# A change to a kernel

A Trainium2 kernel in raw Bass. Each change is traced through the code before it is run; then its result is given, and at the end why.

## The inputs

From the reference program:

~~~python
D_MODEL = 1024
BATCH = 1
SEQ = 256
DEPTH = 2
DEC_BATCH = 8
DEC_SEQ = 1
PAST_LEN = 1024
PAGE_SIZE = 128
N_EVEN = (DEPTH + 1) // 2
N_ODD = DEPTH // 2
MIX_WIDTH = D_MODEL
CONV_CH = MIX_WIDTH // 2
CONV_GROUPS = 8
CONV_W = 3
SGU_CH = MIX_WIDTH // 2
SGU_GROUPS = 4
SGU_GROUP_CH = SGU_CH // SGU_GROUPS
CHUNK = 128
N_HEADS = 16
HEAD_DIM = MIX_WIDTH // N_HEADS
N_KV_HEADS = 4
GROUP = N_HEADS // N_KV_HEADS
ROPE_DIM = HEAD_DIM // 4
ROPE_THETA = 500000.0
IDX_HEADS = 8
IDX_DIM = 64
IDX_ROPE_DIM = IDX_DIM // 4
TOPK_MAX = 256
Q_BLOCK = 64
D_FF = 256 * ((8 * D_MODEL // 3 + 255) // 256)
N_EXPERTS = 8
TOP_K = 2
D_EXPERT = D_MODEL
ALPHA = (2 * DEPTH) ** 0.25
BETA = (8 * DEPTH) ** -0.25
LN_EPS = 1e-5
EVEN_IN = 3 * CONV_CH + 2 * SGU_CH
EVEN_SPLITS = [CONV_CH, 2 * CONV_CH, 3 * CONV_CH, 3 * CONV_CH + SGU_CH]
Q_END = N_HEADS * HEAD_DIM
K_END = Q_END + N_KV_HEADS * HEAD_DIM
V_END = K_END + N_KV_HEADS * HEAD_DIM
QI_END = V_END + IDX_HEADS * IDX_DIM
~~~

The reference program's inputs, by name, type and shape:

~~~text
x_prompt: float32 [1, 256, 1024]
x_sample: float32 [8, 1, 1024]
cache_k: float32 [1, 80, 128, 4, 64]
cache_v: float32 [1, 80, 128, 4, 64]
cache_kidx: float32 [1, 80, 128, 64]
state_conv: float32 [1, 8, 2, 512]
page_table: int32 [8, 8]
ln1_g: float32 [2, 1024]
ln1_b: float32 [2, 1024]
ln2_g: float32 [2, 1024]
ln2_b: float32 [2, 1024]
w_in_even: float32 [1, 1024, 2560]
conv_w: float32 [1, 3, 512]
sgu_ln_g: float32 [1, 512]
sgu_ln_b: float32 [1, 512]
sgu_w: float32 [1, 4, 128, 128]
sgu_b: float32 [1, 4, 128]
w_out_even: float32 [1, 1024, 1024]
ffn_w1: float32 [1, 1024, 2816]
ffn_w3: float32 [1, 1024, 2816]
ffn_w2: float32 [1, 2816, 1024]
w_in_odd: float32 [1, 1024, 2120]
w_out_odd: float32 [1, 1024, 1024]
router_w: float32 [1, 1024, 8]
router_b: float32 [1, 8]
moe_w1: float32 [1, 8, 1024, 1024]
moe_w3: float32 [1, 8, 1024, 1024]
moe_w2: float32 [1, 8, 1024, 1024]
~~~

## The kernel

This version passes the check below. Parts that the changes do not touch are left out, as marked.

~~~python
from contextlib import ExitStack
import numpy as np
import concourse.bass as bass
from concourse import mybir
F32 = mybir.dt.float32
I32 = mybir.dt.int32
U32 = mybir.dt.uint32
ALU = mybir.AluOpType
ACT = mybir.ActivationFunctionType
AX = mybir.AxisListType.X
P = 128
D = 1024
KD = D // P
TP, TS = 256, 8
T = TP + TS
CH = 512
# ... lines 17 to 19 left out
CAP = 96
WIDE = 128
ROUNDS = -(-(TP + TS) // CAP)
MAXP = NE + 6
# ... lines 24 to 32 left out
NSLOT = 6
# ... lines 34 to 37 left out
class Count:
    def __init__(self, sem):
        self.sem, self.base, self.k, self.phase = sem, 0, 0, 0
    def inc(self, ins, by=1):
        ins.then_inc(self.sem, by)
        self.k += by
        return self.base + self.k
    def enter(self, i, per):
        self.start, self.per = self.base + self.k, per
        self.base, self.k, self.phase = self.start + i * per, 0, self.start
    def leave(self, n):
        assert self.k == self.per, (self.k, self.per)
        self.base, self.k = 0, self.start + n * self.per
        self.phase = 0
def build(nc, x_cols, cache_k, cache_v, cache_kidx, state_conv, state_cols, vec_cols, page_table,
# ... lines 53 to 57 left out
    with ctx:
# ... lines 59 to 61 left out
        def sem(name):
            return ctx.enter_context(nc.semaphore(name))
# ... lines 64 to 71 left out
        cache = sb("cache", [P, 2048])
        square = sb("square", [P, 5, P])
# ... lines 74 to 121 left out
        fin = sb("fin", [P, 3, 16])
# ... lines 123 to 127 left out
        before = square[:, 3, :]
        all1 = square[:, 4, :]
        ps = [ctx.enter_context(nc.psum_tensor(f"ps{i}", [P, 512], F32)) for i in range(8)]
# ... lines 131 to 160 left out
        tail = hT[:, 17:22, :].rearrange("p c t -> p (c t)")
# ... lines 162 to 171 left out
        xrow = flat(hT)[:, 0:3072].rearrange("p (t d) -> p t d", t=3)
# ... lines 173 to 182 left out
        lfin = spare[:, 500:516]
        sgate = spare[0:8, 520:584].rearrange("p (k s) -> p k s", k=2)
# ... lines 185 to 188 left out
        olast = flat(yT)[:, 0:CH]
# ... lines 190 to 207 left out
        gbc = [flat(sqT)[:, D * a:D * a + D] for a in range(2)]
        res = scr[:, :].rearrange("p (t k d) -> p t k d", t=3, k=2)
# ... lines 210 to 216 left out
        slab_in = [sem(f"slab_in{s}") for s in range(NSLOT + 1)]
# ... lines 218 to 243 left out
        qw_done = sem("qw_done")
        k_in = [sem(f"k_in{i}") for i in range(2)]
        v_in = [sem(f"v_in{i}") for i in range(2)]
        k_mm = sem("k_mm")
        smax_done, sexp_done = sem("smax_done"), sem("sexp_done")
        spt_done, spt_copied, sv_done, om_done = sem("spt_done"), sem("spt_copied"), sem("sv_done"), sem("om_done")
        so_t, so_done = sem("so_t"), sem("so_done")
# ... lines 251 to 256 stand in the diff
        chosen, counted, passes_ready = sem("chosen"), sem("counted"), sem("passes_ready")
        sel_ready, sel_done, sel_copied = sem("sel_ready"), sem("sel_done"), sem("sel_copied")
        xg_in, rowk_ready, gb_in = sem("xg_in"), sem("rowk_ready"), sem("gb_in")
        list_ready, xq_t, xq_copied = sem("list_ready"), sem("xq_t"), sem("xq_copied")
        k_used, m_used, w13_done, w2_done = sem("k_used"), sem("m_used"), sem("w13_done"), sem("w2_done")
        gated, h_done, h_t, h_copied, o_free = sem("gated"), sem("h_done"), sem("h_t"), sem("h_copied"), sem("o_free")
        res_in = [sem(f"res_in{t}") for t in range(3)]
        zeros_ready, rows_cleared = sem("zeros_ready"), sem("rows_cleared")
        own_ready, sum_done, lpart, lfold = sem("own_ready"), sem("sum_done"), sem("lpart"), sem("lfold")
        fvar, fstd, final_ready = sem("fvar"), sem("fstd"), sem("final_ready")
# ... lines 267 to 278 left out
        G_UP = G_EOUT + KD
# ... lines 280 to 284 left out
        def tiles_at(i):
            return (0, 3, 6, 8, 12, 14, 16)[i] if isinstance(i, int) else 3 * i - 2
        def rows_at(i):
            return CAP * i if isinstance(i, int) and i < 4 else CAP * i + WIDE - CAP
        def home(s, i):
            return (s - (min(i, 3) if isinstance(i, int) else 3)) % (NSLOT + 1)
        def moe_slab(s, i):
            where = slot[home(s, i)][:, :] if home(s, i) < NSLOT else seventh
            if s < 4:
                return where.rearrange("p (k w n) -> p k w n", k=2, w=2)
            return where.rearrange("p (k n) -> p k n", k=4)
# ... lines 296 to 299 left out
        def _(sp):
            last = [None] * NSLOT
            def slot_free(s, value):
                if last[s] is not None:
                    sp.wait_ge(group_done, last[s])
                last[s] = value
            def load(s, dst, src):
                sp.dma_start(dst, src).then_inc(slab_in[s], 16)
            w = w_in_even[0].rearrange(kdim, p=P)
            for n, (s, c) in enumerate(zip(S_EIN, EIN_ORDER)):
# ... lines 310 to 318 left out
                else:
                    if n == 1:
                        sp.wait_ge(first_in, 16)
                    else:
                        sp.wait_ge(slab_in[S_EIN[n - 2]], 16)
# ... lines 324 to 330 left out
            with sp.Fori(0, 2) as i:
                for n, s in enumerate(S_UP):
# ... lines 333 to 335 left out
                    load(s, b, w3[:, :, bass.ds(i * 1280 + n * 256, 256)])
            for n, s in enumerate(S_UP):
                last[s] = G_UP + 20 + 4 * (n + 1)
            slot_free(S_UPLAST, G_DOWN)
            a, b = up_views(S_UPLAST)
            load(S_UPLAST, a, w1[:, :, 2560:2816])
            load(S_UPLAST, b, w3[:, :, 2560:2816])
            w2 = ffn_w2[0].rearrange("(u k p) n -> p u k n", p=P, u=2)
            before = [last[s] for s in S_DOWN]
            with sp.Fori(0, 2) as i:
                for n, s in enumerate(S_DOWN):
                    sp.wait_ge(group_done, before[n] + i * (G_DOWN + 2 * (n // 2 + 1) - before[n]))
                    load(s, slab(s, 11, 256), w2[:, n % 2, :, bass.ds(i * 512 + (n // 2) * 256, 256)])
            for n, s in enumerate(S_DOWN):
                last[s] = G_DOWN + 4 + 2 * (n // 2 + 1)
# ... lines 351 to 357 left out
            load(S_OIN[0], slab(S_OIN[0], KD, 512), w[:, :, 1536:2048])
# ... lines 359 to 361 left out
            load(S_OIN[2], slab(S_OIN[2], KD, 512), w[:, :, 1024:1536])
            for c in range(2):
                slot_free(S_OIN[3 + c], G_OIN + 14 + 4 * c)
                v = slab(S_OIN[3 + c], KD, 512)
                for i in range(4):
                    for a in range(2):
                        src = 512 * c + 256 * a + 64 * i
                        load(S_OIN[3 + c], v[:, :, P * i + 64 * a:P * i + 64 * a + 64], w[:, :, src:src + 64])
# ... lines 370 to 372 left out
            sp.dma_start(tail[:, 0:682], c_tail[:, :]).then_inc(mask_in, 16)
            def load_keys(b):
                sp.dma_start(places[b], k_pages[b].rearrange("p g x -> p (g x)")).then_inc(k_in[b % 2], 16)
            sp.wait_ge(group_done, G_OIN + 4)
            load_keys(0)
            load_keys(2)
            for c, s in enumerate(S_OOUT):
                slot_free(s, G_OOUT + 4 * (c + 1))
                for half in range(2):
                    v = slab(s, KD, 512)[64 * half:64 * half + 64]
                    for j in range(2):
                        src = w_out_odd[0, 512 * j + 256 * half:512 * j + 256 * half + 256, 512 * c:512 * c + 512]
                        load(s, v[:, 4 * j:4 * j + 4, :], src.rearrange("(i d) n -> d i n", d=64))
            def load_expert(s, e, i):
                if s < 4:
                    for w, src in enumerate((moe_w1[0], moe_w3[0])):
# ... lines 389 to 396 stand in the diff
                elif s == 4:
                    sp.wait_ge(m_used, i + 1)
                else:
                    sp.wait_ge(w13_done if s == 3 else w2_done, tiles_at(i + 1))
            sp.wait_ge(z_copied, 2)
            sp.dma_start(conv_p[0, 0], zrow[0:2, :]).then_inc(even_stored, 16)
            sp.dma_start(conv_s[0, :, 1, :], zrow[2:10, :]).then_inc(even_stored, 16)
# ... lines 404 to 420 left out
            sp.dma_start(ki_s[0, :, 0], kit[0:8, 2, :]).then_inc(kv_stored, 16)
            sp.wait_ge(so_done, 1)
            for s in range(4):
                load_expert(s, 0, 0)
            for s in (4, 5):
                slot_free(s, None)
                load_expert(s, 0, 0)
            sp.wait_ge(passes_ready, 1)
            many = sp.value_load(npass[0:1, 0:1], min_val=1, max_val=MAXP - 7)
            sp.wait_ge(list_ready, 1)
            def next_expert(i):
                e = sp.value_load(qlist[0:1, i:i + 1] if isinstance(i, int) else qlist[0:1, bass.ds(i, 1)],
                                  min_val=0, max_val=2 * NE - 1) % NE
                for s in range(NSLOT):
                    if not isinstance(i, int) or i > 3:
                        used(s, i - 1)
                    elif s:
                        used(s - 1, i - 1)
                    elif i > 1:
                        used(5, i - 2)
                    load_expert(s, e, i)
            next_expert(1)
            for i in range(2, 6):
                next_expert(i)
            with sp.Fori(6, many + 7) as i:
# ... lines 446 to 451 stand in the diff
                sp.dma_start(y_s[:, 0, 256 * j:256 * j + 256], ys[32 * j:32 * j + 8, :]).then_inc(y_stored, 16)
            for stored, n in ((even_stored, 3), (state_stored, 1), (kv_stored, 6), (y_stored, 6)):
                sp.wait_ge(stored, 16 * n)
        @block.gpsimd
        def _(pool):
            pool.memset(ones[:], 1.0 / D).then_inc(pool_consts, 1)
            pool.memset(one8[:], 1.0).then_inc(pool_consts, 1)
            pool.iota(iota24[:], pattern=[[0, 3], [1, 8]], base=0, channel_multiplier=0,
                      allow_small_or_imprecise_dtypes=True).then_inc(pool_consts, 1)
            pool.iota(iotac[:], pattern=[[1, CAP]], base=1, channel_multiplier=0,
# ... lines 462 to 473 left out
            pool.affine_select(out=wsT, in_=wsT, pattern=[[0, 4], [1, P]], compare_op=ALU.is_ge, fill=0.0,
                               base=0, channel_multiplier=-1).then_inc(causal_w, 1)
            pool.dma_start(conv_s[0, :, 0, :], str_[1:16:2, :]).then_inc(state_stored, 16)
            pool.wait_ge(slab_in[S_EIN[1]], 16)
# ... lines 478 to 492 left out
            off = lambda a, b: bass.IndirectOffsetOnAxis(ap=idx[:, a, b:b + 1].bitcast(U32), axis=0)
# ... lines 494 to 542 left out
            for a, v in enumerate((ln2_g, ln2_b)):
                pool.dma_start(cache[:, D * a:D * a + D], v[1:2, :].to_broadcast([P, D])).then_inc(gb_in, 16)
            for a, v in enumerate((ln1_g, ln1_b)):
                pool.dma_start(gbc[a], v[1:2, :].to_broadcast([P, D])).then_inc(gb_in, 16)
            pool.wait_ge(rows_cleared, 16)
            pool.wait_ge(rowk_ready, 1)
            for t in range(3):
                m = P if t < 2 else 8
                pool.wait_ge(xhat_done, t + 1)
                for k in range(2):
                    pool.indirect_dma_start(out=r_rows, out_offset=bass.IndirectOffsetOnAxis(
                                                ap=rowk[0:m, t, k:k + 1].bitcast(U32), axis=0),
                                            in_=xrow[0:m, t, :], in_offset=None).then_inc(rows_stored, 16)
            pool.wait_ge(rows_stored, 96)
            pool.dma_start(xg[0:CAP], r_rows[CAP:2 * CAP, :]).then_inc(xg_in, 16)
            pool.dma_start(fold4, c_comb[:, NE:NE + P]).then_inc(gb_in, 16)
            for a, v in enumerate((ln2_g, ln2_b)):
                for j in range(4):
                    pool.dma_start(lgb[32 * j:32 * j + 32, a, :],
                                   v[1:2, 256 * j:256 * j + 256].to_broadcast([32, 256])).then_inc(gb_in, 16)
            def rows_of(i, n):
                return r_rows[rows_at(i):rows_at(i) + n, :] if isinstance(i, int) else r_rows[bass.ds(rows_at(i), n), :]
            def one_pass(i, nt, fetch=CAP):
                pool.wait_ge(xq_t, 2 * i + 4)
                pool.dma_start(xg[0:fetch], rows_of(i + 2, fetch)).then_inc(xg_in, 16)
                pool.wait_ge(o_free, tiles_at(i + 1))
                rows = rows_of(i, 32 * nt).rearrange("(t p) n -> p t n", p=32)
                for j in range(4):
                    pool.dma_start(rows[:, :, 256 * j:256 * j + 256],
                                   orow[32 * j:32 * j + 32, 0:nt]).then_inc(rows_stored, 16)
            one_pass(0, 3, THIN)
            one_pass(1, 3, WIDE)
            one_pass(2, 2, THIN)
            one_pass(3, 4, THIN)
            one_pass(4, 2)
            one_pass(5, 2)
            pool.wait_ge(passes_ready, 1)
            many = pool.value_load(npass[0:1, 0:1], min_val=1, max_val=MAXP - 7)
# ... lines 581 to 594 stand in the diff
            loads = [Count(s) for s in slab_in]
            got = [0]
            def arrived(s, by=16):
                loads[s].k += by
                pe.wait_ge(slab_in[s], loads[s].base + loads[s].k)
            def bank():
                g = done.base + done.k
                if done.phase + done.k >= NB:
                    pe.wait_ge(group_free, g - (NB - 1))
                return ps[(done.phase + done.k) % NB]
            def group(lhs, rhs, n, m=P, ready=None, mid=None):
                out = bank()[0:m, 0:T]
                for k in range(n):
# ... lines 608 to 611 left out
                    mm = pe.matmul(out, lhs(k), rhs(k), start=(k == 0), stop=(k == n - 1))
                done.inc(mm)
# ... lines 614 to 625 left out
            def strips(c, src, ready):
# ... lines 627 to 631 left out
                for a, (v, k) in enumerate(((src, c - 1), (sqT, c - 1), (src, c), (sqT, c))):
# ... lines 633 to 738 left out
            for i in range(2):
                for pair in range(2):
# ... lines 741 to 743 left out
                    for j in range(2):
                        c = 4 * i + 2 * pair + j
                        first = (lambda k: (group_free, G_UP + 2 * k + 2)) if c == 0 else None
# ... lines 747 to 771 left out
            def dots(u):
                t, c0 = u // 2, 2 * (u % 2)
                L = P * (t + 1)
# ... lines 775 to 831 left out
            for i in range(KD):
# ... lines 833 to 853 left out
                if i == 7:
# ... lines 855 to 859 left out
                    pe.transpose(ps[6][0:8, 128:192], hT[0:64, KI, TP:T], square[0:64, 0, 0:64]).then_inc(tok_t, 1)
# ... lines 861 to 881 left out
            def logits(u):
                t, c0 = u // 4, 2 * (u % 4)
                L = P * (t + 1)
# ... lines 885 to 1001 left out
            for t in range(4):
                m = 8 if t == 2 else P
                out = ps[6][0:m, 320 + 8 * t:328 + 8 * t]
                last = min(t, 2)
# ... lines 1006 to 1023 left out
            for u in range(3):
                pe.wait_ge(sel_copied, (1, 1, 2)[u])
# ... lines 1026 to 1030 left out
            many = pe.value_load(npass[0:1, 0:1], min_val=1, max_val=MAXP - 7)
# ... lines 1032 to 1037 left out
            def gate_up(i, nt, cap=None):
                base, cap = tiles_at(i), cap or 32 * nt
                first = isinstance(i, int) and i == 0
                pe.wait_ge(xq_copied, 1 if first else 2 * i + 2)
                for k in range(KD):
                    if first and k == KD // 2:
                        pe.wait_ge(xq_copied, 2)
                    if k % 2 == 0:
                        arrived(home(k // 2, i), 32)
                    for t in range(nt):
                        for j in range(4):
                            mm = pe.matmul(ps[t][32 * j:32 * j + 32, :].rearrange("p (w n) -> p w n", w=2),
                                           xgT[:, cap * k + 32 * t:cap * k + 32 * t + 32],
                                           moe_slab(k // 2, i)[:, k % 2, :, 256 * j:256 * j + 256],
                                           start=(k == 0), stop=(k == KD - 1))
                        if k == KD - 1:
                            mm.then_inc(w13_done, 1)
                    if k in (1, 3, 5):
                        mm.then_inc(k_used, 1)
            def turn_hidden(i, nt, t):
                base = tiles_at(i)
                turned = (3, 7, 3) if nt < 4 else (2, 3, 2, 3)
                pe.wait_ge(h_done, base + (t + 1 if nt < 4 else max(t + 1, 3 + t % 2)))
                if t >= 2:
                    pe.wait_ge(h_copied, base + t - 1)
# ... lines 1063 to 1065 left out
            def one_pass(i, nt, after):
                base = tiles_at(i)
                def down(t, m):
                    if m % 4 == 0:
                        pe.wait_ge(h_copied, base + t + 1)
                    for j in range(4):
                        mm = pe.matmul(ps[4 + t][32 * j:32 * j + 32, 0:256],
                                       hTs[:, t, m % 2, 32 * (m // 2):32 * (m // 2) + 32],
                                       moe_slab(4 + m // 4, i)[:, m % 4, 256 * j:256 * j + 256], start=(m == 0), stop=(m == KD - 1))
                    return mm
                gate_up(i, nt)
                if not isinstance(i, int) or i:
                    pe.wait_ge(o_free, tiles_at(i))
                turn_hidden(i, nt, 0)
                turn_hidden(i, nt, 1)
                pe.wait_ge(xg_in, 16 * (i + 1))
                rows_t(after)
# ... lines 1083 to 1097 stand in the diff
                turn_hidden(i, 2, 0)
                pe.wait_ge(sel_ready, 4)
                for t in range(3):
                    m = P if t < 2 else 8
                    mm = pe.transpose(ps[0][:, P * t:P * t + m], share[0:m, t].rearrange("p h s -> p (h s)"),
                                      square[0:m, 0, 0:m])
                mm.then_inc(sel_done, 1)
                turn_hidden(i, 2, 1)
                def down(m, half):
                    return pe.matmul(ps[4 + half][64 * half:64 * half + 64, :], hTl[:, m % 2, m // 2, :],
                                     moe_slab(4 + m // 4, i)[:, m % 4, 512 * half:512 * half + 512],
                                     start=(m == 0), stop=(m == KD - 1))
                def bank_of(t, half):
                    return ps[2 * t + half][:, :]
                def own_sum(t):
                    for half in range(2):
                        pe.matmul(bank_of(t, half), ident, xrow[:, t, 512 * half:512 * half + 512], start=True, stop=False)
                def last_sum(t):
                    for half in range(2):
                        mm = pe.matmul(bank_of(t, half), shareT[64 * half:64 * half + 64, P * t:P * t + P],
                                       olast[64 * half:64 * half + 64, :],
# ... lines 1119 to 1156 stand in the diff
            one_pass(1, 3, THIN)
            one_pass(2, 2, WIDE)
            one_pass(3, 4, THIN)
            one_pass(4, 2, THIN)
# ... lines 1161 to 1167 stand in the diff
            last_pass(many + 6)
        @block.scalar
        def _(act):
            act.wait_ge(first_in, 16)
            act.dma_start(square[:], c_square.rearrange("a p q -> p a q")).then_inc(consts_in, 16)
            norms, cen = [0], [0]
            def squares(n, src, ready):
# ... lines 1175 to 1177 left out
            def open_norm(raw, scaled, g0, g, b):
                act.mul(scaled[:, :, T], vec[:, g:g + KD], -1.0)
                act.copy(scaled[:, :, T + 1], vec[:, b:b + KD])
                for c in range(KD):
                    act.wait_ge(group_free, g0 + c + 1)
                    act.activation(sqT[:, c, :], raw[:, c, :], ACT.Square).then_inc(sq_done, 1)
                    act.activation(scaled[:, c, 0:T], raw[:, c, :], ACT.Identity,
                                   scale=vec[:, g + c:g + c + 1]).then_inc(rg_done, 1)
            def norm(n, dst, src, g, b, between=None):
                norms[0] += 1
                act.wait_ge(var_done, norms[0])
                act.activation(rstd[:], var[:], ACT.Sqrt, bias=eps[:, 0:1]).then_inc(std_done, 1)
                for c in range(n):
                    cen[0] += 1
                    act.wait_ge(centred, cen[0])
                    act.activation(dst[:, c, :], src[:, c, :], ACT.Identity, scale=vec[:, g + c:g + c + 1],
                                   bias=vec[:, b + c:b + c + 1]).then_inc(x_ready, 1)
                    if between:
                        between(c)
            def silus(m):
                if m < 2:
                    act.wait_ge(fold_done, 2 * m + 1)
                    act.activation(silu[:, m, :], silu[:, m, :], ACT.Silu,
                                   bias=fc[:, 4 * m + 1:4 * m + 2]).then_inc(silu_done, 1)
# ... lines 1202 to 1223 left out
            def bias_qi(i):
                act.wait_ge(fold_done, 4 + i + 1)
                act.activation(hT[:, QI + i, :], hT[:, QI + i, :], ACT.Identity,
                               bias=fc[:, 2 * i + 1:2 * i + 2]).then_inc(biased, 1)
# ... lines 1228 to 1230 left out
            def evac(i, dst):
                act.wait_ge(group_done, G_OIN + i + 1)
                act.copy(dst, ps[(G_OIN + i) % NB][:, 0:T]).then_inc(group_free, 1)
            def relus(u):
                L = P * (u // 2 + 1)
                for half in range(2):
# ... lines 1237 to 1241 left out
                    act.activation(rel[half][:, :, 0:L], src, ACT.Relu, scale=0.125).then_inc(rel_done, 1)
# ... lines 1243 to 1255 left out
            for i in range(KD):
# ... lines 1257 to 1260 left out
                if i == 2:
                    act.wait_ge(sdots_done, 1)
                    for half in range(2):
                        act.activation(relB[:, 512 * half:512 * half + 512], ps[5 + half][:, :], ACT.Relu,
                                       scale=0.125).then_inc(srel_done, 1)
                    act.activation(relB[:, 1024:1040], ps[7][:, 256:272], ACT.Relu, scale=0.125).then_inc(srel_done, 1)
                if i == 3:
                    act.wait_ge(sscore_done, 1)
                    for e in range(2):
                        act.copy(X[:, 512 * e:512 * e + 512], ps[5 + e][:, :]).then_inc(x_copied, 1)
                    act.copy(X[:, 1024:1032], ps[7][:, 272:280]).then_inc(x_copied, 1)
                if i == 6:
                    act.wait_ge(tok_t, 1)
                    for t in range(2):
                        act.copy(ktv[:, t, :], ps[5 + t][:, :]).then_inc(tok_copied, 1)
                if i == 7:
                    act.wait_ge(tok_t, 2)
                    act.copy(kvs[:], ps[5][0:8, :]).then_inc(tok_copied, 1)
                    act.copy(kit[:, 0:2, :], ps[6][:, 0:128].rearrange("p (t d) -> p t d", t=2)).then_inc(tok_copied, 1)
                    act.copy(kit[0:8, 2, :], ps[6][0:8, 128:192]).then_inc(tok_copied, 1)
            def exps(u, half):
                L = P * (u // 4 + 1)
                act.wait_ge(lg_read, 2 * u + half + 1)
                for c in range(2):
                    col = 4 * (u % 4) + 2 * c + half
                    row_ = S[u % 2][:, half, c, 0:L]
                    ins = act.activation(row_, row_, ACT.Exp, bias=stat[:, col:col + 1],
                                         accum_out=stat[:, 16 + col:17 + col])
                ins.then_inc(exp_done, 1)
            def probs_by_key(u, half):
# ... lines 1291 to 1295 left out
                act.copy(PT[v % 3][:, 0:n], ps[6][:, 0:n]).then_inc(pt_copied, 1)
# ... lines 1297 to 1305 left out
            for u in range(8):
# ... lines 1307 to 1314 left out
                if u == 3:
                    act.wait_ge(smax_done, 1)
                    act.activation(SS, SS, ACT.Exp, bias=sst[:, 2:3], accum_out=sst[:, 3:4]).then_inc(sexp_done, 1)
# ... lines 1318 to 1322 left out
                if u == 5:
                    act.wait_ge(spt_done, 2)
                    act.copy(PTs[0:8, 8, :], ps[3][0:8, 0:P]).then_inc(spt_copied, 1)
            heads_out(7)
            act.activation(tstd, eps[:, 0:1].to_broadcast([P, 3]), ACT.Sqrt)
            for c in range(KD):
                if c == KD - 1:
                    act.wait_ge(l_done, 1)
                    act.copy(lsb, ps[6][:, 0:T]).then_inc(l_copied, 1)
# ... lines 1332 to 1334 left out
                act.copy(xrow[0:8, 2, P * c:P * c + P], ps[TURN[c % 3]][0:8, 2 * P:3 * P]).then_inc(xt_copied, 1)
            act.wait_ge(tvar_done, 3)
            act.activation(tstd, mv[:, :, 1], ACT.Sqrt, bias=eps[:, 0:1]).then_inc(tstd_done, 1)
            act.wait_ge(tscale_done, 1)
            act.wait_ge(xt_copied, KD)
            for t in range(3):
                m = P if t < 2 else 8
                act.activation(xrow[0:m, t, :], xrow[0:m, t, :], ACT.Identity, scale=tscale[0:m, t:t + 1],
                               bias=nbias[0:m, t:t + 1]).then_inc(xhat_done, 1)
            for a in range(2):
                act.wait_ge(sel_done, a + 1)
                act.copy(hmid[:, 2 * a:(2, 3)[a], :].rearrange("p u n -> p (u n)"),
                         ps[(3, 7)[a]][:, 0:(512, 256)[a]]).then_inc(sel_copied, 1)
# ... lines 1348 to 1351 left out
            many = act.value_load(npass[0:1, 0:1], min_val=1, max_val=MAXP - 7)
            def silus_of(i, nt):
                base = tiles_at(i)
                for t in range(nt):
                    act.wait_ge(w13_done, base + t + 1)
                    if t >= 2:
                        act.wait_ge(h_done, base + t - 1)
                    act.activation(silug[:, t % 2, :], ps[t][:, 0:256], ACT.Silu).then_inc(gated, 1)
            def one_pass(i, nt):
                base = tiles_at(i)
                turned = (3, 7, 3) if nt < 4 else (2, 3, 2, 3)
                silus_of(i, nt)
                for t in range(nt):
                    act.wait_ge(h_t, base + t + 1)
                    act.copy(hTs[:, t].rearrange("p h q -> p (h q)"), ps[turned[t]][:, 0:256]).then_inc(h_copied, 1)
# ... lines 1367 to 1372 left out
            with act.Fori(6, many + 6) as i:
                one_pass(i, 3)
            silus_of(many + 6, 2)
            act.activation(tstd, eps[:, 0:1].to_broadcast([P, 3]), ACT.Sqrt)
            base = tiles_at(many + 6)
            for t in range(2):
                act.wait_ge(h_t, base + t + 1)
                act.copy(hTl[:, :, :, 32 * t:32 * t + 32],
                         ps[(3, 7)[t]][:, 0:256].rearrange("p (h j s) -> p h j s", h=2, j=4)).then_inc(h_copied, 1)
# ... lines 1382 to 1394 stand in the diff
        def _(dve):
            V = nc.vector
            chain = Count(dchain)
            free = Count(group_free)
            norms = [0]
            def mark(ins):
                return chain.inc(ins)
            def link(ins):
                dve.wait_ge(dchain, chain.inc(ins))
            def filled(ahead=0):
                dve.wait_ge(group_done, free.base + free.k + 1 + ahead)
                return ps[(free.phase + free.k + ahead) % NB]
            def residual(n, out, x):
                for c in range(n):
                    free.inc(V.scalar_tensor_tensor(out=out[:, c, :], in0=x[:, c, :], scalar=ALPHA,
                                                    in1=filled()[:, 0:T], op0=ALU.mult, op1=ALU.add))
            folds, parts = [0], [0]
            def fold_a(i, dst):
                b = filled()
                link(V.tensor_copy(fc[:, 2 * i:2 * i + 2], b[:, T:T + 2]))
                free.inc(V.scalar_tensor_tensor(out=dst, in0=mean[:], scalar=fc[:, 2 * i:2 * i + 1],
# ... lines 1416 to 1423 left out
            def open_norm(src, first, step):
# ... lines 1425 to 1431 left out
                V.tensor_tensor(var[:], ps[5][:, 0:T], var[:], ALU.subtract).then_inc(var_done, 1)
                fold_a(0, first)
                less = lambda c: mark(V.tensor_tensor(src[:, c, :], src[:, c, :], mean[:], ALU.subtract))
                at = [less(0), less(1)]
                dve.wait_ge(std_done, norms[0])
                link(V.reciprocal(rstd[:], rstd[:]))
                fold_b(first)
                for c in range(KD):
                    if c + 2 < KD:
                        at.append(less(c + 2))
                    dve.wait_ge(dchain, at[c])
                    V.tensor_tensor(src[:, c, :], src[:, c, :], rstd[:], ALU.mult).then_inc(centred, 1)
                    step(c)
            def norm(n, src):
                norms[0] += 1
                scale = float(KD // n)
# ... lines 1448 to 1450 left out
                V.scalar_tensor_tensor(out=var[:], in0=ps[5][:, 0:T], scalar=scale, in1=var[:],
                                       op0=ALU.mult, op1=ALU.subtract).then_inc(var_done, 1)
                dve.wait_ge(std_done, norms[0])
                link(V.reciprocal(rstd[:], rstd[:]))
                at = [mark(V.tensor_tensor(src[:, 0, :], src[:, 0, :], mean[:], ALU.subtract))]
                for c in range(n):
                    if c + 1 < n:
                        at.append(mark(V.tensor_tensor(src[:, c + 1, :], src[:, c + 1, :], mean[:], ALU.subtract)))
                    dve.wait_ge(dchain, at[c])
# ... lines 1460 to 1462 left out
            for row in range(4):
                ins = V.memset(strip[32 * row:32 * row + 1, row % 2:row % 2 + 1], 1.0)
            ins.then_inc(strip_ready, 1)
# ... lines 1466 to 1507 left out
            for t in range(2):
                ins = V.tensor_copy(vtok[:, t, :], ps[6 + t][:, :])
            ins.then_inc(vt_copied, 1)
# ... lines 1511 to 1552 left out
            for m in range(2, 20):
                silus.k += 1
                dve.wait_ge(silu_done, silus.base + silus.k)
                hidden(m, hT[:, m, :])
            for m in range(2):
                silus.k += 1
                dve.wait_ge(silu_done, silus.base + silus.k)
# ... lines 1560 to 1598 left out
            def weigh(u):
                t, c0 = u // 2, 2 * (u % 2)
                L = P * (t + 1)
                if u == 0:
                    dve.wait_ge(sc_clear, 2)
                for half in range(2):
                    v = 2 * u + half
                    dve.wait_ge(rel_done, v + 1)
                    for c in range(2):
                        wgt = wit[:, t, 2 * (c0 + c) + half:2 * (c0 + c) + half + 1]
                        ins = V.scalar_tensor_tensor(out=sc[:, t, 0:L], in0=rel[half][:, c, 0:L], scalar=wgt,
# ... lines 1610 to 1612 left out
                    ins.then_inc(rel_used, 1)
                    dve.wait_ge(rel_used, v + 1)
            def select(t, rounds):
                L = P * (t + 1)
# ... lines 1617 to 1671 left out
            for j in range(2):
                q = hT[:, QQ + 4 * j:QQ + 4 * j + 4, TP:T].rearrange("p x b -> p b x")
                for half, rows in ((0, lo), (1, hi)):
                    at = slice(16 + 8 * j + 4 * half, 20 + 8 * j + 4 * half)
                    ins = V.tensor_copy(qw[rows, j, :, at], q[rows])
            ins.then_inc(qw_done, 1)
            def masked_logits(u):
                t = u // 4
                L = P * (t + 1)
# ... lines 1681 to 1693 left out
            def shares(u):
                dve.wait_ge(exp_done, 2 * u + 2)
                col = 4 * (u % 4)
                V.reciprocal(stat[:, 32 + col:36 + col], stat[:, 16 + col:20 + col]).then_inc(rs_done, 1)
# ... lines 1698 to 1749 left out
            for j in range(2):
                ins = V.tensor_copy(yT[:, 4 * j:4 * j + 4, TP:T],
                                    ps[2][:, 32 * j:32 * j + 32].rearrange("p (b g) -> p g b", b=8))
            ins.then_inc(so_done, 1)
            heads(7)
            def part(c):
                dve.wait_ge(xt_copied, c + 1)
                for t in range(3):
                    m = P if t < 2 else 8
                    ins = V.bn_stats(bnp[0:m, t, 6 * c:6 * c + 6], xrow[0:m, t, P * c:P * c + P])
                ins.then_inc(part_read, 1)
# ... lines 1761 to 1790 left out
            V.tensor_tensor(gate[:, 0, :], top[:, :, 1], top[:, :, 0], ALU.subtract).then_inc(route_in, 1)
# ... lines 1792 to 1843 left out
            for k in range(2):
                link(V.tensor_tensor(tmp8b[:], tmp8[:], choice[:, k], ALU.mult))
                link(V.tensor_reduce(out=rowf[:, k, :], in_=tmp8b[:], axis=AX, op=ALU.add))
                ins = V.tensor_copy(rowk[:, :, k], rowf[:, k, :])
            ins.then_inc(rowk_ready, 1)
            def rows_by_channel(banks, base, cap):
                for a in range(2):
                    dve.wait_ge(xq_t, base + a + 1)
                    for c in range(4 * a, 4 * a + 4):
                        ins = V.tensor_scalar(xgT[:, cap * c:cap * c + cap], ps[banks[a]][:, cap * (c % 4):cap * (c % 4) + cap],
                                              vec[:, V_LN1G + 8 + c:V_LN1G + 9 + c], vec[:, V_LN1B + 8 + c:V_LN1B + 9 + c],
                                              ALU.mult, ALU.add)
                    ins.then_inc(xq_copied, 1)
# ... lines 1857 to 1868 left out
            for c in range(KD):
                ins = V.tensor_scalar(xgT[:, CAP * c:CAP * c + CAP].rearrange("p (u s) -> p u s", u=3),
# ... lines 1871 to 1873 left out
                if c % 4 == 3:
                    ins.then_inc(xq_copied, 1)
# ... lines 1876 to 1879 left out
            dve.wait_ge(rows_stored, 96)
            dve.wait_ge(gb_in, 64)
            for a, (op0, op1) in enumerate(((ALU.mult, ALU.mult), (ALU.mult, ALU.add))):
                for t in range(3):
                    m = P if t < 2 else 8
                    mine, wide_ = xrow[0:m, t, :], gbc[a][0:m]
# ... lines 1886 to 1888 left out
            def one_pass(i, nt, after):
                base = tiles_at(i)
                for t in range(nt):
                    dve.wait_ge(gated, base + t + 1)
                    V.tensor_tensor(hmid[:, t, :], silug[:, t % 2, :], ps[t][:, 256:512], ALU.mult).then_inc(h_done, 1)
                rows_by_channel((0, 1), 2 * i + 2, after)
                dve.wait_ge(rows_stored, 96 + 64 * i)
                for t in range(nt):
                    dve.wait_ge(w2_done, base + t + 1)
                    V.tensor_copy(orow[:, t, :], ps[4 + t][:, 0:256]).then_inc(o_free, 1)
# ... lines 1899 to 1901 left out
            link(V.tensor_scalar(lrel, rowf[:], lbase, 1.0, ALU.subtract, ALU.add))
# ... lines 1903 to 1907 left out
            mark(V.tensor_tensor(ggate, gate[:, 2:4, :], lgate, ALU.subtract))
            link(V.tensor_tensor(lsum, lgate[:, 0, :], lgate[:, 1, :], ALU.add))
            for k in range(2):
                mark(V.tensor_scalar(sgate[:, k, :], square[0:8, 0, 0:32], ggate[0:8, k, 2:3], None, ALU.mult))
# ... lines 1912 to 1920 left out
            many = dve.value_load(npass[0:1, 0:1], min_val=1, max_val=MAXP - 7)
            with dve.Fori(6, many + 6) as i:
                one_pass(i, 3, CAP)
            tail = Count(tchain)
            then = lambda ins: dve.wait_ge(tchain, tail.inc(ins))
            def own(t):
                a, b = res[:, t, 0, :], res[:, t, 1, :]
                dve.wait_ge(res_in[t], 32)
                then(V.scalar_tensor_tensor(out=a, in0=a, scalar=ggate[:, 0, t:t + 1], in1=xrow[:, t, :],
# ... lines 1930 to 1972 stand in the diff
            then(V.reciprocal(lfin[:, 11:12], lfin[:, 10:11]))
            V.scalar_tensor_tensor(out=ys, in0=ys, scalar=lfin[:, 11:12], in1=lgb[:, 1, :],
                                   op0=ALU.mult, op1=ALU.add).then_inc(final_ready, 1)
def constants():
    square = np.zeros((5, P, P), np.float32)
    square[0] = np.eye(P)
    for h in (0, 64):
        for i in range(8):
            square[1, h + i + 8, h + i] = -1.0
            square[1, h + i, h + i + 8] = 1.0
    square[2] = np.roll(np.eye(P), 64, axis=0)
    square[3] = np.triu(np.ones((P, P)), 1)
    square[4] = 1.0
# ... lines 1986 to 2000 left out
    for half in range(2):
# ... lines 2002 to 2005 left out
    tail = np.zeros((P, 682), np.float32)
    tail[:, 0:128] = row[:, None] // 16 == row[None, :] // 16
    tail[:, 128:136] = np.where(row[:, None] // 16 == np.arange(8)[None, :], 0.0, NEG)
    tail[:, 136] = np.where(row % 16 == 0, -1.0, float(TOPK_S))
    first = (row % 16).astype(np.uint32) << np.uint32(28)
    first = np.where(row % 16 >= 8, first ^ np.uint32(0x80000000), first ^ np.uint32(0xFFFFFFFF)).astype(np.uint32)
    tail[:, 137] = np.where(row % 16 == 0, np.float32(-3e38), first.view(np.float32))
    query = row % 16
    for par in range(2):
        tail[:, 138 + 256 * par:394 + 256 * par] = (
            (row[:, None] % 32 // 16 == par) & (np.arange(256)[None, :] // 64 == query[:, None] // 4))
    tail[:, 650:682] = (row[:, None] // 16 == np.arange(32)[None, :] // 4) & (
# ... lines 2018 to 2035 left out
def kernel(**inputs):
# ... lines 2037 to 2040 left out
    rows = np.concatenate([given["x_prompt"][0], given["x_sample"][:, 0]], 0)
# ... lines 2042 to 2061 left out
~~~

## The check

Each version is built for the chip and then run in the instruction-level simulator with its race detector on. The run must end, and the outputs must be finite and agree with the reference within bounds. A version can fail by a data race, a semaphore race, a deadlock, NaN or inf, wrong values, a read of memory that it has not written, or a refusal by the build. The simulator fills memory that was never written with NaN and refuses most reads of bytes that still belong to an earlier tile.

## Change 1, to the kernel above

~~~diff
--- before.py
+++ after.py
@@ -251,6 +251,8 @@
         route_in, route_done, gate_e = sem("route_in"), sem("route_done"), sem("gate_e")
         xt_t, xt_copied, rows_stored = sem("xt_t"), sem("xt_copied"), sem("rows_stored")
         passes_stored = sem("passes_stored")
+        xhat1_done, gained, final1_ready, nbias1_done = (sem("xhat1_done"), sem("gained"), sem("final1_ready"),
+                                                         sem("nbias1_done"))
         wr_ready, wr_t, wr_copied = sem("wr_ready"), sem("wr_t"), sem("wr_copied")
         part_read, tvar_done, tstd_done, tscale_done = sem("part_read"), sem("tvar_done"), sem("tstd_done"), sem("tscale_done")
         l_done, l_copied, xhat_done = sem("l_done"), sem("l_copied"), sem("xhat_done")
@@ -389,8 +391,11 @@
                         rows = src[bass.ds(e, 1), 256 * s:256 * s + 256, :]
                         load(home(s, i), moe_slab(s, i)[:, :, w, :], rows.rearrange("e (k p) n -> p (e k) n", p=P))
                 else:
-                    rows = moe_w2[0][bass.ds(e, 1), CH * (s - 4):CH * (s - 4) + CH, :]
-                    load(home(s, i), moe_slab(s, i), rows.rearrange("e (k p) n -> p (e k) n", p=P))
+                    for half in range(2):
+                        at = CH * (s - 4) + CH // 2 * half
+                        rows = moe_w2[0][bass.ds(e, 1), at:at + CH // 2, :]
+                        load(home(s, i), moe_slab(s, i)[:, 2 * half:2 * half + 2, :],
+                             rows.rearrange("e (k p) n -> p (e k) n", p=P))
             def used(s, i):
                 if s < 3:
                     sp.wait_ge(k_used, 3 * i + s + 1)
@@ -446,6 +451,8 @@
                 next_expert(i)
             for t in range(2):
                 sp.wait_ge(final_ready, t + 1)
+                if t == 1:
+                    sp.wait_ge(final1_ready, 1)
                 sp.dma_start(y_p[0, P * t:P * t + P, :], res[:, t, 0, :]).then_inc(y_stored, 16)
             sp.wait_ge(final_ready, 3)
             for j in range(4):
@@ -581,14 +588,21 @@
             with pool.Fori(6, many + 6) as i:
                 one_pass(i, 3)
             pool.wait_ge(rows_stored, 96 + 64 * (many + 6))
-            pool.wait_ge(w13_done, tiles_at(many + 6) + 1)
-            pool.sem_inc(passes_stored, 1)
             for t in range(3):
                 m = P if t < 2 else 8
+                if t < 2:
+                    if t:
+                        pool.wait_ge(k_used, 3 * many + 21)
+                    pool.sem_inc(passes_stored, 1)
                 for k in range(2):
                     pool.indirect_dma_start(out=res[0:m, t, k, :], out_offset=None, in_=r_rows,
                                             in_offset=bass.IndirectOffsetOnAxis(
                                                 ap=rowk[0:m, t, k:k + 1].bitcast(U32), axis=0)).then_inc(res_in[t], 16)
+            a = res[:, 1, 0, 512:D]
+            pool.wait_ge(xhat1_done, 1)
+            pool.tensor_tensor(a, a, cache[:, 512:D], ALU.mult).then_inc(gained, 1)
+            pool.wait_ge(gained, 1)
+            pool.tensor_tensor(a, a, cache[:, D + 512:2 * D], ALU.add).then_inc(final1_ready, 1)
         @block.tensor
         def _(pe):
             done = Count(group_done)
@@ -1083,15 +1097,19 @@
                 arrived(home(4, i))
                 for t in range(nt):
                     for m in range(4):
+                        if t == 0 and m == 2:
+                            arrived(home(4, i))
                         mm = down(t, m)
                     if t + 2 < nt:
                         turn_hidden(i, nt, t + 2)
                 mm.then_inc(m_used, 1)
-                arrived(home(5, i))
-                for t in range(nt):
-                    for m in range(4, KD):
-                        mm = down(t, m)
-                    mm.then_inc(w2_done, 1)
+                for first in (4, 6):
+                    arrived(home(5, i))
+                    for t in range(nt):
+                        for m in range(first, first + 2):
+                            mm = down(t, m)
+                        if first == 6:
+                            mm.then_inc(w2_done, 1)
             def last_pass(i):
                 gate_up(i, 2, CAP)
                 pe.wait_ge(o_free, tiles_at(i))
@@ -1119,38 +1137,36 @@
                                        start=False, stop=True)
                     mm.then_inc(sum_done, 1)
                 pe.wait_ge(h_copied, tiles_at(i) + 2)
-                arrived(home(4, i))
-                for m in range(4):
-                    for half in range(2):
-                        mm = down(m, half)
-                mm.then_inc(m_used, 1)
-                arrived(home(5, i))
-                for m in range(4, KD):
+                for m in range(KD):
+                    if m % 2 == 0:
+                        arrived(home(4 + m // 4, i))
+                    if m == 6:
+                        pe.wait_ge(sel_copied, 3)
+                        for t in range(2):
+                            pe.wait_ge(own_ready, t + 1)
+                            own_sum(t)
+                        pe.wait_ge(gb_in, 208)
+                        pe.wait_ge(res_in[2], 32)
+                        for n, (lhs, rows) in enumerate(((square[0:8, 0, 0:32], xrow[0:8, 2, :]),
+                                                         (sgate[:, 0, :], res[0:8, 2, 0, :]),
+                                                         (sgate[:, 1, :], res[0:8, 2, 1, :]))):
+                            for j in range(4):
+                                pe.matmul(ps[6][32 * j:32 * j + 32, 0:256], lhs, rows[:, 256 * j:256 * j + 256],
+                                          start=(n == 0), stop=False)
                     for half in range(2):
                         mm = down(m, half)
                         if m == KD - 1:
                             mm.then_inc(w2_done, 1)
-                pe.wait_ge(sel_copied, 3)
-                pe.wait_ge(own_ready, 1)
-                own_sum(0)
+                    if m == 3:
+                        mm.then_inc(m_used, 1)
                 pe.wait_ge(o_free, tiles_at(i) + 2)
                 last_sum(0)
-                pe.wait_ge(gb_in, 208)
-                for n, (lhs, rows) in enumerate(((square[0:8, 0, 0:32], xrow[0:8, 2, :]), (sgate[:, 0, :], res[0:8, 2, 0, :]),
-                                                 (sgate[:, 1, :], res[0:8, 2, 1, :]))):
-                    if n == 1:
-                        pe.wait_ge(res_in[2], 32)
-                    for j in range(4):
-                        mm = pe.matmul(ps[6][32 * j:32 * j + 32, 0:256], lhs, rows[:, 256 * j:256 * j + 256],
-                                       start=(n == 0), stop=False)
+                last_sum(1)
                 for j in range(4):
                     at = slice(64 * (j // 2), 64 * (j // 2) + 64)
                     mm = pe.matmul(ps[6][32 * j:32 * j + 32, 0:256], shareT[at, 2 * P:2 * P + 32],
                                    olast[at, 256 * (j % 2):256 * (j % 2) + 256], start=False, stop=True)
                 mm.then_inc(sum_done, 1)
-                pe.wait_ge(own_ready, 2)
-                own_sum(1)
-                last_sum(1)
                 pe.wait_ge(lpart, 1)
                 pe.matmul(ps[7][:, 16:18], fold4, lfin[:, 6:8], start=True, stop=True).then_inc(lfold, 1)
             one_pass(0, 3, CAP)
@@ -1161,7 +1177,7 @@
             one_pass(5, 2, CAP)
             with pe.Fori(6, many + 6) as i:
                 for s in range(NSLOT):
-                    loads[home(s, i)].enter(i - 6, 32 if s < 4 else 16)
+                    loads[home(s, i)].enter(i - 6, 32)
                 one_pass(i, 3, CAP)
                 for s in range(NSLOT):
                     loads[home(s, i)].leave(many)
@@ -1382,13 +1398,15 @@
             act.wait_ge(sel_done, 3)
             act.copy(shareT[:, 0:T], ps[0][:, 0:T]).then_inc(sel_copied, 1)
             act.wait_ge(rows_stored, 96 + 64 * (many + 6))
-            for half in range(2):
-                act.wait_ge(w2_done, base + half + 1)
-                at = slice(64 * half, 64 * half + 64)
-                act.copy(olast[at, :], ps[4 + half][at, :]).then_inc(o_free, 1)
+            act.wait_ge(w2_done, base + 1)
+            act.copy(olast[0:64, :], ps[4][0:64, :]).then_inc(o_free, 1)
             for t in range(2):
                 act.wait_ge(fvar, t + 1)
                 act.activation(fin[:, t, 14:15], fin[:, t, 13:14], ACT.Sqrt, bias=eps[:, 0:1]).then_inc(fstd, 1)
+            act.wait_ge(nbias1_done, 1)
+            for half in (1, 0):
+                act.activation(res[:, 1, 0, 512 * half:512 * half + 512], ps[2 + half][:, :], ACT.Identity,
+                               scale=fin[:, 1, 15:16], bias=lfin[:, 14:15]).then_inc(xhat1_done, 1)
             act.wait_ge(fvar, 3)
             act.activation(lfin[:, 10:11], lfin[:, 9:10], ACT.Sqrt, scale=-1.0, bias=eps[:, 0:1]).then_inc(fstd, 1)
         @block.vector
@@ -1930,43 +1948,48 @@
                                             op0=ALU.mult, op1=ALU.add))
                 V.scalar_tensor_tensor(out=xrow[:, t, :], in0=b, scalar=ggate[:, 1, t:t + 1], in1=a,
                                        op0=ALU.mult, op1=ALU.add).then_inc(own_ready, 1)
-            def centre(t):
-                dve.wait_ge(sum_done, 1 + 2 * t)
+            def spread(t):
+                dve.wait_ge(sum_done, 1 + t)
                 for h in range(2):
                     ins = V.bn_stats(fin[:, t, 6 * h:6 * h + 6], ps[2 * t + h][:, :])
                 then(ins)
                 V.bn_aggr(fin[:, t, 12:14], fin[:, t, 0:12]).then_inc(fvar, 1)
-                dve.wait_ge(fvar, t + 1)
-                for h in range(2):
-                    tail.inc(V.scalar_tensor_tensor(out=res[:, t, 0, 512 * h:512 * h + 512], in0=ps[2 * t + h][:, :],
-                                                    scalar=fin[:, t, 12:13], in1=cache[:, 512 * h:512 * h + 512],
-                                                    op0=ALU.subtract, op1=ALU.mult))
-            def scale(t):
-                a = res[:, t, 0, :]
-                dve.wait_ge(fstd, t + 1)
-                then(V.reciprocal(fin[:, t, 15:16], fin[:, t, 14:15]))
-                V.scalar_tensor_tensor(out=a, in0=a, scalar=fin[:, t, 15:16], in1=cache[:, D:2 * D],
-                                       op0=ALU.mult, op1=ALU.add).then_inc(final_ready, 1)
             base = tiles_at(many + 6)
             for t in range(2):
                 dve.wait_ge(gated, base + t + 1)
                 V.tensor_tensor(hmid[:, t, :], silug[:, t % 2, :], ps[t][:, 256:512], ALU.mult).then_inc(h_done, 1)
             own(0)
             own(1)
-            centre(0)
-            dve.wait_ge(sum_done, 2)
+            dve.wait_ge(rows_stored, 96 + 64 * (many + 6))
+            dve.wait_ge(w2_done, base + 2)
+            V.tensor_copy(olast[64:128, :], ps[5][64:128, :]).then_inc(o_free, 1)
+            spread(0)
+            spread(1)
+            dve.wait_ge(fstd, 2)
+            then(V.reciprocal(fin[:, 0:2, 15:16], fin[:, 0:2, 14:15]))
+            V.scalar_tensor_tensor(out=lfin[:, 14:15], in0=fin[:, 1, 12:13], scalar=-1.0, in1=fin[:, 1, 15:16],
+                                   op0=ALU.mult, op1=ALU.mult).then_inc(nbias1_done, 1)
+            dve.wait_ge(sum_done, 3)
             then(V.tensor_copy(ys, ps[6][:, 0:256]))
             then(V.bn_stats(lfin[:, 0:6], ys))
             then(V.bn_aggr(lfin[:, 6:8], lfin[:, 0:6]))
             V.scalar_tensor_tensor(out=lfin[:, 7:8], in0=lfin[:, 6:7], scalar=lfin[:, 6:7], in1=lfin[:, 7:8],
                                    op0=ALU.mult, op1=ALU.add).then_inc(lpart, 1)
-            scale(0)
-            centre(1)
+            for h in range(2):
+                ins = V.scalar_tensor_tensor(out=res[:, 0, 0, 512 * h:512 * h + 512], in0=ps[h][:, :],
+                                             scalar=fin[:, 0, 12:13], in1=cache[:, 512 * h:512 * h + 512],
+                                             op0=ALU.subtract, op1=ALU.mult)
+            then(ins)
+            V.scalar_tensor_tensor(out=res[:, 0, 0, :], in0=res[:, 0, 0, :], scalar=fin[:, 0, 15:16], in1=cache[:, D:2 * D],
+                                   op0=ALU.mult, op1=ALU.add).then_inc(final_ready, 1)
             dve.wait_ge(lfold, 1)
             then(V.tensor_copy(lfin[:, 12:14], ps[7][:, 16:18]))
             V.scalar_tensor_tensor(out=lfin[:, 9:10], in0=lfin[:, 12:13], scalar=lfin[:, 12:13], in1=lfin[:, 13:14],
                                    op0=ALU.mult, op1=ALU.subtract).then_inc(fvar, 1)
-            scale(1)
+            a = res[:, 1, 0, 0:512]
+            dve.wait_ge(xhat1_done, 2)
+            then(V.tensor_tensor(a, a, cache[:, 0:512], ALU.mult))
+            V.tensor_tensor(a, a, cache[:, D:D + 512], ALU.add).then_inc(final_ready, 1)
             then(V.scalar_tensor_tensor(out=ys, in0=ys, scalar=lfin[:, 12:13], in1=lgb[:, 0, :],
                                         op0=ALU.subtract, op1=ALU.mult))
             dve.wait_ge(fstd, 3)
~~~

### Trace

1. The hunks in order.
 - Four new semaphores: `xhat1_done`, `gained`, `final1_ready`, `nbias1_done`.
 - The w2 slab (s = 4, 5) is loaded as two DMAs of 256 rows, so `slab_in` gains 32 per pass.
 - SP waits on `final1_ready` before storing tile 1.
 - Pool: the gathers into `res` lose the `w13_done` wait, and t = 1 gains `k_used >= 3*many+21`. Pool also applies gain and bias to the upper half of `res[:,1,0]`.
 - PE `one_pass`: `arrived` runs twice per w2 slab, and m runs 4,5 then 6,7 over all t.
 - `last_pass`: `own_sum` and the `ps[6]` group move to m == 6, and `last_sum(1)` moves forward.
 - The Fori `enter` has per = 32.
 - ACT copies only the lower half of `olast` and normalizes tile 1 from `ps[2]`, `ps[3]`.
 - DVE copies the upper half of `olast`; `centre` and `scale` are replaced by `spread` and inline code; `lfin[:,14]` is new.

2. Slab shapes. For s = 4, half 1, `at` = 256; for s = 5 it is 512 and 768. The 256 rows split into k = 2 by p = 128 and fill `[:, 2:4, :]` of the `p (k n)` view with k = 4. Matmul m reads index m % 4, which is the same row block. The sizes agree.

3. Slab counts. In `one_pass`, `arrived(home(4,i))` runs before the loop and at t == 0, m == 2: 16 + 16. `arrived(home(5,i))` runs at first = 4 and 6: 32. Slots 0..3 of the expert use `arrived(...,32)`. Thus `leave` sees k == per == 32. For symbolic i, `home` gives 4, 5, 6, 0, 1, 2, all distinct. The last pass arrives at m = 0, 2 (s = 4) and m = 4, 6 (s = 5). Counts match.

4. Can the first 16 be met by increments of the second half? Both DMAs go out back to back from SP on one semaphore. The Trainium skill's DMA page warns that a wait below the full total may pass with mixed partial increments when two DMAs share a semaphore. That is a true hardware hazard: eight from each would pass. Whether the simulator models completion that finely is not printed. The kernel's `dve.wait_ge(gb_in, 64)` has the same form: Pool adds nine more DMAs to `gb_in`, nothing orders that wait before them, and that version passes. `load_keys(0)` and `load_keys(2)` also share `k_in[0]` in flight, though their waits are left out. This stays open as a risk for C or B, with evidence that prefix waits on one queue are accepted.

5. Slab reuse: `used(4,i)` waits on `m_used`, raised after m = 0..3 of every t; `used(5,i)` waits on `w2_done` at `tiles_at(i+1)`, raised only at first == 6 after m = 7 of each t. The groups of different t stay open in `ps[4+t]`, one bank each, so no `first_mm` clears another group's bits.

6. Pool gather. `k_used` rises 3 per pass: passes 0..many+5 give 3*many+18, and k = 5 of the last gate_up gives 3*many+21. The third weight slab of the last pass has home (2-3)%7 = 6, the `seventh`, read at k = 4, 5; that wait covers it. `res` t = 0 takes 2048 columns of `scr`, t = 1, 2 the next 4096, and `seventh` holds 2*2*1024 = 4096. The offset of `seventh` is left out; the sizes fit columns 2048:6144 exactly. The old `w13_done` wait let tile 1's k = 7 reads of `xgT` continue, so `xgT` was not being protected by it. Nothing printed shows a conflict for t = 0.

7. Is there a cycle at m == 6? PE waits `sel_copied` 3 (ACT, after the `h_copied` copies), `own_ready` 1 and 2 (DVE, after `res_in[0]`, `res_in[1]`), `gb_in` 208 (2+2+1+8 = 13 DMAs) and `res_in[2]`. Pool needs only stored rows and `k_used`, both earlier. DVE runs `own(0)`, `own(1)` before its `w2_done` wait. No cycle.

8. Banks at m == 6. `own_sum` writes `ps[0..3]`. `ps[0]`, `ps[1]` were read by silu and the hidden product, before `own_ready`, and the share copy precedes `sel_copied` 3. `ps[3]` and `ps[7]` were copied before `h_copied` +2. `ps[6]` was evacuated under `o_free >= tiles_at(i)`. The open groups in `ps[4]`, `ps[5]` are separate banks. `sgate` was written on DVE before `own_ready`.

9. `olast`. ACT waits `w2_done` base+1, raised by half 0 at m = 7, and reads `ps[4]` while PE may write `ps[5]`. DVE waits base+2 and reads `ps[5]`. Both first wait for the final `rows_stored`. PE waits `o_free` base+2, the full sum of both increments; Pool's last lower threshold is base, met by the passes before either copy is released.

10. `sum_done` goes 1, 2, 3 by `last_sum(0)`, `last_sum(1)` and the `ps[6]` close. `spread(t)` waits 1+t, and `ys` waits 3. The removed `fvar` wait on DVE is covered by `fstd >= 2`, since ACT waits `fvar` t+1 for each.

11. ACT normalization: `nbias1_done` follows the reciprocal, which `then` completed. It computes x*rstd - mean*rstd, the right value. `lfin[:,14]` is inside 500:516 and its other printed uses stop at column 13. DVE meanwhile reads `ps[6]`, `ps[0]`, `ps[1]`, ACT `ps[2]`, `ps[3]`. Their `spread(1)` reads finished before `fvar` 2.

12. Pool's half. ACT issues half 1 first, so `xhat1_done` 1 means columns 512:1024 (ScalarE is FIFO). Pool waits, multiplies by `cache[:,512:D]`, waits `gained`, then adds `cache[:,D+512:2*D]`. All operands are SBUF. The cache load precedes through PE's `gb_in` 208, `sum_done`, `fvar`, `fstd`, `nbias1_done`. DVE takes 0:512 after `xhat1_done` 2. SP waits both `final_ready` 2 and `final1_ready`.

13. Tail cycle: ACT finishes tile 1 before waiting `fvar` 3; DVE raises that after `lfold`, which needs only `lpart`. The `res[:,0,0]` halves: only h = 1 goes through `then`; VectorE's strict queue puts h = 0 earlier, the same arrangement `spread` uses with `bn_stats`. Nothing circular remains.

14. Weighing: counts, banks and the tail all close on printed lines. The riskiest new accesses are the half-slab reads on a shared semaphore and the early t = 0 gather; the latter's memory map is left out. The t = 1 gather is closed by `pool.wait_ge(k_used, 3 * many + 21)`. A pass is expected, with a race as the likeliest failure.

Verdict before the run: it passes the check (chance of passing: 76 in 100).

### Result

The version failed with a semaphore race.

~~~text
SemaphoreRace: PE (I-3062) waits for semaphore $112 slab_in4 >= 192, which can be met by SP (I-255) (incremented it to 192) and also by SP (I-256) (incremented it to 208): on hardware the wait may pass after either.
~~~

## Trying a fix

Step 4 found this hazard: PE's first-half wait, `slab_in4 >= 192`, can also be met by SP I-256, the second half, which reaches 208. The second halves need their own semaphores; three, chosen by `home(s, i) % 3`, keep unfinished halves apart, for both w2 slabs and `last_pass`.

~~~diff
--- before.py
+++ after.py
@@ -252,4 +252,5 @@
         xt_t, xt_copied, rows_stored = sem("xt_t"), sem("xt_copied"), sem("rows_stored")
         passes_stored = sem("passes_stored")
+        half_in = [sem(f"half_in{s}") for s in range(3)]
         xhat1_done, gained, final1_ready, nbias1_done = (sem("xhat1_done"), sem("gained"), sem("final1_ready"),
                                                          sem("nbias1_done"))
@@ -395,6 +396,7 @@
                         at = CH * (s - 4) + CH // 2 * half
                         rows = moe_w2[0][bass.ds(e, 1), at:at + CH // 2, :]
-                        load(home(s, i), moe_slab(s, i)[:, 2 * half:2 * half + 2, :],
-                             rows.rearrange("e (k p) n -> p (e k) n", p=P))
+                        landed = half_in[home(s, i) % 3] if half else slab_in[home(s, i)]
+                        sp.dma_start(moe_slab(s, i)[:, 2 * half:2 * half + 2, :],
+                                     rows.rearrange("e (k p) n -> p (e k) n", p=P)).then_inc(landed, 16)
             def used(s, i):
                 if s < 3:
@@ -608,8 +610,13 @@
             done = Count(group_done)
             loads = [Count(s) for s in slab_in]
+            halves = [Count(s) for s in half_in]
             got = [0]
             def arrived(s, by=16):
                 loads[s].k += by
                 pe.wait_ge(slab_in[s], loads[s].base + loads[s].k)
+            def arrived_half(s):
+                c = halves[s % 3]
+                c.k += 16
+                pe.wait_ge(c.sem, c.base + c.k)
             def bank():
                 g = done.base + done.k
@@ -1099,5 +1106,5 @@
                     for m in range(4):
                         if t == 0 and m == 2:
-                            arrived(home(4, i))
+                            arrived_half(home(4, i))
                         mm = down(t, m)
                     if t + 2 < nt:
@@ -1105,5 +1112,5 @@
                 mm.then_inc(m_used, 1)
                 for first in (4, 6):
-                    arrived(home(5, i))
+                    (arrived if first == 4 else arrived_half)(home(5, i))
                     for t in range(nt):
                         for m in range(first, first + 2):
@@ -1140,5 +1147,5 @@
                 for m in range(KD):
                     if m % 2 == 0:
-                        arrived(home(4 + m // 4, i))
+                        (arrived_half if m % 4 else arrived)(home(4 + m // 4, i))
                     if m == 6:
                         pe.wait_ge(sel_copied, 3)
@@ -1178,8 +1185,12 @@
             with pe.Fori(6, many + 6) as i:
                 for s in range(NSLOT):
-                    loads[home(s, i)].enter(i - 6, 32)
+                    loads[home(s, i)].enter(i - 6, 32 if s < 4 else 16)
+                    if s > 3:
+                        halves[home(s, i) % 3].enter(i - 6, 16)
                 one_pass(i, 3, CAP)
                 for s in range(NSLOT):
                     loads[home(s, i)].leave(many)
+                    if s > 3:
+                        halves[home(s, i) % 3].leave(many)
             last_pass(many + 6)
         @block.scalar
~~~

Each half wait now counts one DMA, and SP issues the next load on that semaphore only after `m_used`, `w13_done` or `w2_done` shows that PE is past the wait. In the loop, homes 1 and 2 give two different half counts of 16 per pass, so `leave` balances. Three more semaphores must fit the 256 on the core, of which some are reserved. The early gather into `res` at t = 0, whose memory map is left out, could still race behind this fault. Chance of passing: 77 in 100.

The patched version passed the check.

The run confirms that separate counts for the second halves remove the race and that the early t = 0 gather passes too; the patched version was not run on a chip. The patch cures the fault: both w2 slabs stay split in every pass, with no wait added. It gives up three more semaphores. The choice of three rather than one per slab home was not tested alone. Of the three semaphores named before the run, only `m_used` and `w2_done` show that PE is past a wait for half a slab of the same pass: `w13_done` is raised in `gate_up`, ahead of those waits in the same pass.

## Why change 1 failed

For a wait for at least a count of DMA increments, an increment that it did not count must be ordered after the wait or after the increments it counted. The second half had neither order: SP issued it with no wait in between, and nothing orders DMAs across engines.

Before the change each w2 slab was one DMA, PE waited for its 16, and the next load into that slot waited in `used`.

A run on the chip could be harmed: the Trainium skill's DMA page reports stale data in one test program on trn2 when a later DMA's engine increments fill the count, so `down` could read weights that have not landed (not run).

The trace in hindsight. Step 4 found the right place and the right mechanism, then let it go. It wrote that "eight from each would pass" and left the question open with "evidence that prefix waits on one queue are accepted".

That evidence was `dve.wait_ge(gb_in, 64)` and the two `load_keys` calls. The first differs in the printed code: the four counted DMAs are followed by `pool.wait_ge(rows_stored, 96)`, a wait for the six scatters that Pool issued after them, before `fold4` adds to `gb_in`, while the slab halves go out with no wait between them. The second was offered although, as the step itself says, its waits are not printed.

The step also made the outcome depend on whether the simulator models increments engine by engine. That was not needed: two unordered 16-count DMAs already let a wait on the lower total be met by either.

The w1/w3 load shows the contrast: its two DMAs are awaited with 32, while the new w2 load was awaited 16 at a time. Step 3 recounted the totals correctly, but matching totals say nothing about the intermediate wait. Step 14 named these reads among the riskiest accesses, beside the t = 0 gather, and still forecast a pass. The patched version kept that gather and passed.

To carry over. When several DMAs raise one semaphore, check for each wait that every increment it does not count is ordered after the wait or after the increments it counts. Where neither holds, add such an order, wait for the full total, or give the part its own semaphore.
